# Gated token-mixing block with sixteen-expert feed-forward and per-token embedding gate

A Trainium2 kernel in Tile, and a series of changes to it. Each change is traced through the code, then its result is given.

Four mixing branches are gated, merged and projected on the tensor engine, with operands split into high and low parts mostly by the scalar and vector engines. A router then selects 64 rows for each of sixteen experts. Experts 0 to 13 run in one loop and experts 14 and 15 after it, and most of their weights stream in by `sp.dma_start` into tiles that `place` takes in turn from the pools `ring` (3 slots) and `big` (7 slots). The embedding gate reads eight resident tiles `WG`, scaled once by `g3`, in `base` for all rows and in `finish_gate` for the rows of the last two experts. Tracked reads and writes order the engines, and a tile gets its slot at its first write, once an earlier holder's last reader is done.

## The inputs

The reference program's inputs, by name, type and shape:

~~~text
x: float32 [1, 512, 1024]
p: float32 [1, 1, 512, 256]
norm1_g: float32 [1, 1024]
w_in: float32 [1, 1024, 6304]
b_gate: float32 [1, 4096]
hy_conv_w: float32 [1, 3, 768]
hy_conv_b: float32 [1, 768]
hf_w1: float32 [1, 33, 64]
hf_b1: float32 [1, 64]
hf_freq: float32 [1, 2, 64]
hf_w2: float32 [1, 64, 64]
hf_b2: float32 [1, 64]
hf_w3: float32 [1, 64, 1024]
hy_skip: float32 [1, 2, 256]
q_norm_g: float32 [1, 256]
w_uq: float32 [1, 256, 384]
kv_norm_g: float32 [1, 128]
w_ukv: float32 [1, 128, 512]
rpb: float32 [1, 4, 15, 31]
w_br: float32 [1, 4, 256, 1024]
w_out: float32 [1, 1024, 1024]
norm2_g: float32 [1, 1024]
w_router: float32 [1, 1024, 16]
w_e_gate: float32 [1, 16, 1024, 1024]
w_e_up: float32 [1, 16, 1024, 1024]
w_e_down: float32 [1, 16, 1024, 1024]
norm3_g: float32 [1, 1024]
w_ple_gate: float32 [1, 1024, 1024]
w_ple_proj: float32 [1, 256, 1024]
final_g: float32 [1024]
~~~

## The kernel

This version passes the check below. Parts that the changes do not touch are left out, as marked.

~~~python
import math
from contextlib import ExitStack, contextmanager, nullcontext
import numpy as np
import concourse.bass as bass
from concourse import mybir
F32 = mybir.dt.float32
F32R = mybir.dt.float32r
I32 = mybir.dt.int32
U32 = mybir.dt.uint32
AF = mybir.ActivationFunctionType
ALU = mybir.AluOpType
AX = mybir.AxisListType
PSUM = bass.MemoryType.PSUM
DRAM = bass.MemoryType.DRAM
D = 1024
T = 512
R, C = 8, 64
EPS = 1e-6
NEG = -1.0e30
TWO_PI_1 = 6.28125
TWO_PI_2 = float(np.float32(2 * math.pi - 6.28125))
TWO_PI_3 = float(np.float32(2 * math.pi - 6.28125 - float(np.float32(2 * math.pi - 6.28125))))
MAGIC = 12582912.0
PI_CLAMP = 3.1415925
TP = np.arange(T)
NAT = (TP % R) * C + TP // R
PAR = np.array([r * C + 2 * c2 + par for par in range(2) for c2 in range(32) for r in range(8)])
BIG = 14
HEAP = 26
MB = 11
NP = 14
LP = 100
FN = (2, 4)
XW = (1, 5, 7)
PW = (3,)
KS = 4
WARM = 4
SOLO = (14, 15)
NEARLY = 8
SM = {}
def _smalls_layout():
    off = 0
    for name, n in (("g1", 8), ("bg", 32), ("cw0", 6), ("cw1", 6), ("cw2", 6), ("cb", 6), ("sk", 4), ("qg", 2),
                    ("kg", 1), ("g3", 8), ("g2", 8), ("fr0", 1), ("fr1", 1), ("fb1", 1), ("fb2", 1)):
        SM[name] = (off, n)
        off += n
    return off
NSM = _smalls_layout()
def shape_constants():
    f = np.arange(256)
    c = {}
    tok = PAR.reshape(4, 128)
    ang = 2 * np.pi * (f[None, None, :] + 0.5) * tok[:, :, None] / 1024.0
    c["c_ht"] = np.concatenate([np.cos(ang), np.sin(ang)], axis=2)
    fi = f.reshape(2, 128)
    ai = 2 * np.pi * (fi[:, :, None] + 0.5) * PAR[None, None, :] / 1024.0
    c["c_hi"] = np.stack([np.cos(ai), np.sin(ai)], axis=2) / 512.0
# ... lines 58 to 73 left out
    c["c_rope"] = np.stack([np.tile(co, (4, 1)), np.tile(si, (4, 1))], axis=1)
# ... lines 75 to 97 left out
    c["c_nat"] = np.tile(NAT[None, :], (128, 1))
    return {k: np.ascontiguousarray(v, dtype=np.float32) for k, v in c.items()}
def layouts(inp):
# ... lines 101 to 129 left out
    o["w_out"] = a["w_out"][0].reshape(4, 2, 128, 2, 512).transpose(3, 0, 2, 1, 4).reshape(8, 128, 1024)
    sm = np.zeros((128, NSM), np.float32)
    def put(name, v):
        off, n = SM[name]
        v = np.asarray(v).reshape(n, -1).T
        sm[:v.shape[0], off:off + n] = v
    put("g1", a["norm1_g"][0])
    put("bg", a["b_gate"][0])
# ... lines 138 to 142 left out
    put("kg", a["kv_norm_g"][0])
    put("g3", a["norm3_g"][0])
    put("g2", a["norm2_g"][0])
    put("fr0", a["hf_freq"][0, 0])
    put("fr1", a["hf_freq"][0, 1])
    put("fb1", a["hf_b1"][0])
    put("fb2", a["hf_b2"][0])
    o["sm"] = sm
    o["hf_w1"] = a["hf_w1"][0]
    o["hf_w2"] = a["hf_w2"][0]
# ... lines 153 to 157 left out
    gate, up = (a[k][0].reshape(16, 8, 128, 1024) for k in ("w_e_gate", "w_e_up"))
    o["w_gu"] = np.concatenate([gate, up], axis=3)
    o["w_dn"] = a["w_e_down"][0].reshape(16, 4, 2, 128, 1024).transpose(0, 1, 3, 2, 4).reshape(16, 4, 128, 2048)
    o["w_ple_gate"] = a["w_ple_gate"][0].reshape(8, 128, 1024)
    o["w_ple_proj"] = a["w_ple_proj"][0].reshape(2, 128, 1024)
    o["pT"] = a["p"][0, 0][NAT].T.reshape(2, 128, T).transpose(1, 0, 2)
# ... lines 164 to 166 left out
def in_order(tc, nc, mark, engine):
    last, on = None, False
    for i in list(nc.cur_bb.bb.instructions):
        if on and i.engine == engine:
            if last is not None:
                tc.add_manual_dep(i, last.name, mybir.DependencyInfo(
                    mybir.DependencyClass.NoSync, mybir.DependencyReason.DATA), reason="in order")
            last = i
        on = on or i is mark
def body(tc, nc, A, out):
    with ExitStack() as ctx:
        _body(ctx, tc, nc, A, out)
def _body(ctx, tc, nc, A, out):
    act, dve, pool, pe, sp = nc.scalar, nc.vector, nc.gpsimd, nc.tensor, nc.sync
    p0 = ctx.enter_context(tc.tile_pool(name="p0", bufs=1))
    dram = ctx.enter_context(tc.tile_pool(name="dram", bufs=1, space=DRAM))
    psum = ctx.enter_context(tc.tile_pool(name="psum", bufs=1, space=PSUM))
    NBANK = {"mm": 2, "pj": 1, "y": 1, "b": 2, "t": 2}
    def ps(tag):
        return psum.tile([128, 512], F32, name=f"ps_{tag}", tag=tag, bufs=NBANK[tag])
    sm = p0.tile([128, NSM], F32, name="sm")
    act.dma_start(sm, A["sm"])
    ident = p0.tile([128, 128], F32, name="ident")
    ones = p0.tile([128, 1], F32, name="ones")
    dve.memset(ones, 1.0)
    rfil = p0.tile([128, 4], F32, name="rfil")
    tiny = ctx.enter_context(tc.tile_pool(name="tiny", bufs=1))
    rbs = p0.tile([128, 512], F32, name="rbs")
    def S(name, i=0):
        o, n = SM[name]
        return sm[:, o + i:o + i + 1]
    act.activation(rfil[:, 0:1], ones, AF.Sin, scale=ones)
    dve.memset(rbs, 0.0)
    warm = ps("y")
    for i in range(WARM):
        pe.matmul(warm, rbs[:, 0:128], rbs, start=True, stop=True)
    hbg = p0.tile([128, 32], F32, name="hbg")
    dve.tensor_scalar(hbg, sm[:, SM["bg"][0]:SM["bg"][0] + 32], 0.5, None, op0=ALU.mult)
    def small(n, tag, dt=F32, bufs=8):
        return tiny.tile([128, 16], dt, name=tag, tag=tag, bufs=bufs)[:, :n]
    def rows(ap, b):
        return bass.AP(tensor=ap.tensor, offset=ap.offset + b * 16 * D, ap=[[D, 16], [C * D, 8], [1, D]])
    def rstd(v, scale, out=None, tag="r"):
        n = v.shape[1]
        ve = small(n, tag + "v", bufs=2)
        dve.tensor_scalar(ve, v, scale, EPS, op0=ALU.mult, op1=ALU.add)
        i = small(n, tag + "i", I32, bufs=2)
        dve.tensor_scalar(i, ve.bitcast(I32), 1, None, op0=ALU.arith_shift_right)
        dve.tensor_scalar(i, i, -1.0, 1597463007.0, op0=ALU.mult, op1=ALU.add)
        if n == 1:
            dve.tensor_scalar(ve, ve, -0.5, None, op0=ALU.mult)
        y = i.bitcast(F32)
        t = small(n, tag + "t", bufs=2)
        for it in range(3):
            if n == 1:
                dve.scalar_tensor_tensor(t, y, ve, y, op0=ALU.mult, op1=ALU.mult)
            else:
                dve.tensor_mul(t, y, y)
                dve.scalar_tensor_tensor(t, t, -0.5, ve, op0=ALU.mult, op1=ALU.mult)
            y2 = y if it < 2 else out if out is not None else small(n, tag + "o", bufs=2)
            dve.scalar_tensor_tensor(y2, t, 1.5, y, op0=ALU.add, op1=ALU.mult)
            y = y2
        return y
    def row_bcast(r, tag="b"):
        p = ps(tag)
        for b in range(4):
            pe.matmul(p[:, b * 128:(b + 1) * 128], r[:, b:b + 1].to_broadcast([128, 128]), ident,
                      start=True, stop=True)
        return p
    ring = ctx.enter_context(tc.tile_pool(name="ring", bufs=3))
    mpool = ctx.enter_context(tc.tile_pool(name="mp", bufs=1))
    def MT(name, dt=F32):
        return mpool.tile([128, 512], dt, name=name, tag="m", bufs=MB)
    def YT(name, dt=F32R):
        return mpool.tile([128, 512], dt, name=name, tag="y", bufs=8)
    ctxL = ctx.enter_context(ExitStack())
    ctxR = ctx.enter_context(ExitStack())
    hpool = ctxL.enter_context(tc.tile_pool(name="hT", bufs=1))
    wsp = ctxL.enter_context(tc.tile_pool(name="wsplit", bufs=2))
    gp = ctxL.enter_context(tc.tile_pool(name="gp", bufs=1))
    rb = ctxL.enter_context(tc.tile_pool(name="rb", bufs=4))
    ctxB = ctxR.enter_context(ExitStack())
    pin = ctxB.enter_context(tc.tile_pool(name="pin", bufs=8, side="right"))
    heap = ctxB.enter_context(tc.tile_pool(name="heap", bufs=HEAP, side="right"))
    def H(name, dt=F32):
        return heap.tile([128, 512], dt, name=name, tag="h")
    def PIN(name):
        return pin.tile([128, 512], F32, name=name, tag="p")
    def U_():
        return gp.tile([128, 528], F32, name="U", tag="U", bufs=2)
    wq = {}
    spare = []
    def room():
        if not spare:
            t = ring.tile([128, 2048], F32, name="w", tag="w")
            spare.extend([t[:, 0:1024], t[:, 1024:2048]])
        return spare.pop(0)
    def wload(key, src):
        t = room()
        sp.dma_start(t, src)
        wq[key] = t
    def wsplit(key):
        raw = wq.pop(key)
        hi = wsp.tile([128, 1024], F32R, name="whi", tag="whi")
        act.copy(hi, raw)
        lo = wsp.tile([128, 1024], F32R, name="wlo", tag="wlo")
        (pool if key in PW else dve).tensor_sub(lo, raw, hi.bitcast(F32))
        return hi, lo
    def split(name, v, alloc=H, eng=dve):
        n, w = v.shape
        hi = (YT if name == "ht" else alloc)(name + "h", F32R)[0:n, 0:w]
        lo = (YT if name == "P" else MT if name == "M" else alloc)(name + "l", F32R)[0:n, 0:w]
        act.copy(hi, v)
        eng.tensor_sub(lo, v, hi.bitcast(F32))
        return hi, lo
    def mms(p, w, ws, m, ms, start, stop):
        mm3(p, w[0][:, ws], w[1][:, ws], m[0][:, ms], m[1][:, ms], start, stop)
# ... lines 284 to 289 left out
    hhi = [hpool.tile([128, 512], F32R, name=f"hhi{k}") for k in range(8)]
    hlo = [hpool.tile([128, 512], F32R, name=f"hlo{k}") for k in range(8)]
    xt_ = []
    for k in range(8):
        t = PIN("xk")
        sp.dma_start(t, A["xT"][:, k])
        if k in XW:
            wload(XW.index(k), A["w_in"][XW.index(k)])
        xt_.append(t)
    w01 = []
    for k in range(8):
        act.activation(hhi[k], xt_[k], AF.Copy, scale=S("g1", k))
        dve.scalar_tensor_tensor(hlo[k], xt_[k], S("g1", k), hhi[k].bitcast(F32), op0=ALU.mult, op1=ALU.subtract)
        if k == 1:
            w01.append(wsplit(0))
# ... lines 305 to 307 left out
    for k in range(8):
        s2 = H("sq")
        act.activation(s2, xt_[k], AF.Square)
        if sq is None:
            sq = s2
        else:
            dve.tensor_add(sq, sq, s2)
    w3 = [H("w3a"), H("w3b")]
    for o in range(2):
        sp.dma_start(w3[o][0:64], A["hf_w3"][:, o * 512:(o + 1) * 512])
    win = []
    for i in range(4):
        t = YT("win", F32)
        sp.dma_start(t, A["c_win"][:, i])
        win.append(t)
    ht = []
    for i in range(4):
        t = H("ht")
        sp.dma_start(t, A["c_ht"][i])
        ht.append(t)
    for m in range(3, 6):
# ... lines 329 to 333 left out
    def sin_layer(p, fr, fb):
        a = H("sa")[0:64]
        dve.tensor_scalar(a, p, S(fb)[0:64], S(fr)[0:64], op0=ALU.add, op1=ALU.mult)
        k = H("sk")[0:64]
        dve.tensor_scalar(k, a, 1.0 / (2 * math.pi), MAGIC, op0=ALU.mult, op1=ALU.add)
        dve.tensor_scalar(k, k, MAGIC, None, op0=ALU.subtract)
        for c in (TWO_PI_1, TWO_PI_2, TWO_PI_3):
            dve.scalar_tensor_tensor(a, k, -c, a, op0=ALU.mult, op1=ALU.add)
        dve.tensor_scalar(a, a, PI_CLAMP, -PI_CLAMP, op0=ALU.min, op1=ALU.max)
        act.activation(a, a, AF.Sin)
        return a
    def mm3(p, whi, wlo, mhi, mlo, start, stop):
        pe.matmul(p, whi, mhi, start=start, stop=False)
        pe.matmul(p, whi, mlo, start=False, stop=False)
        pe.matmul(p, wlo, mhi, start=False, stop=stop)
    def proj(whi, wlo, tag="mm"):
        p = ps(tag)
        for k in range(8):
            s = slice(k * 128, (k + 1) * 128)
            mm3(p, whi[:, s], wlo[:, s], hhi[k], hlo[k], k == 0, k == 7)
        return p
    def proj_in(m, dst, view=None):
        p = proj(*(w01[m] if m < 3 else wsplit(m)), "pj" if m == 2 else "mm")
        if view is None:
            dve.tensor_mul(dst, p, rbs)
        else:
            dve.tensor_mul(view(dst), p.rearrange("p (c a r) -> p a c r", a=2, r=8),
                           rbs.rearrange("p (c a r) -> p a c r", a=2, r=8))
    UC = []
    for m in range(6):
        U = U_()
# ... lines 365 to 391 left out
    for i in range(4):
# ... lines 393 to 399 left out
        P_, M_, Q_ = H("P"), H("M"), H("Q")
# ... lines 401 to 414 left out
    KR, KI = [], []
# ... lines 416 to 498 left out
    Y = {}
    @contextmanager
    def later(n):
        c = tc.cur_priority
        tc.cur_priority = c + n
        yield
        if n:
            tc.cur_priority = c
    def put_y(n, c, t):
        hi = YT("yh")
        act.copy(hi, t)
        lo = YT("yl")
        dve.tensor_sub(lo, t, hi.bitcast(F32))
        Y[n, c] = hi, lo
# ... lines 513 to 526 left out
    M = [MT(f"M{d}") for d in range(8)]
    first = [True] * 8
    def gates(n):
        wbr = []
        for d in range(8):
            wload(("g", n, d), A["w_in"][18 + n * 8 + d])
            t = rb.tile([128, 256], F32, name="wb", tag="wb")
            sp.dma_start(t, A["w_br"][n * 8 + d])
            wbr.append(t)
        for d in range(8):
            bh = rb.tile([128, 256], F32R, name="bh", tag="bh", bufs=2)
            act.copy(bh, wbr[d])
            bl = rb.tile([128, 256], F32R, name="bl", tag="bl", bufs=2)
            dve.tensor_sub(bl, wbr[d], bh.bitcast(F32))
            p = proj(*wsplit(("g", n, d)))
            g = gp.tile([128, 512], F32, name="sg", tag="sg", bufs=3)
            dve.tensor_mul(g, p, rbs)
            act.activation(g, g, AF.Tanh, bias=hbg[:, n * 8 + d:n * 8 + d + 1], scale=0.5)
            q = ps("pj")
            for c in range(2):
                s = slice(c * 128, (c + 1) * 128)
                mm3(q, bh[:, s], bl[:, s], Y[n, c][0], Y[n, c][1], c == 0, c == 1)
            if first[d]:
                dve.scalar_tensor_tensor(M[d], g, 1.0, q, op0=ALU.add, op1=ALU.mult)
                first[d] = False
            else:
                dve.scalar_tensor_tensor(g, g, 1.0, q, op0=ALU.add, op1=ALU.mult)
                dve.tensor_add(M[d], M[d], g)
# ... lines 555 to 557 left out
    for i in range(2):
        sp.dma_start(rpb[i].rearrange("p (h m) -> p h m", h=2), A["rpb"][:, 2 * i:2 * i + 2])
    mk = [H("mk0"), H("mk1")]
    sp.dma_start(mk[0][:, 0:448], A["c_mask"][:, 0:448])
    sp.dma_start(mk[1][:, 0:192], A["c_mask"][:, 448:640])
    BM = {}
    for typ, (m0, nk, mt, mo) in enumerate(((64, 192, 0, 0), (0, 256, 0, 192), (0, 192, 1, 0))):
# ... lines 565 to 591 left out
    KB = ((0, 24, 0), (8, 32, 1), (24, 32, 1), (40, 24, 2))
    PIECES = (((0, 64, 0, 0), (64, 192, 1, 0)), ((0, 128, 1, 0), (128, 256, 2, 0)),
# ... lines 594 to 641 left out
    for i in range(2):
        t = H("rope")
        sp.dma_start(t, A["c_rope"][:, i])
        rope.append(t)
    wuq = []
    for k in range(2):
        t = H("wuq")
        sp.dma_start(t, A["w_uq"][:, k])
        wuq.append(split("wuq", t))
    wukv = H("wukv")
    sp.dma_start(wukv, A["w_ukv"])
    wukv = split("wukv", wukv)
    cs_, sq_ = [], []
# ... lines 655 to 691 left out
    for m in range(4):
# ... lines 693 to 695 left out
        if m < 2:
            act.copy(qT[2 * m][0:64], p[0:64])
            act.copy(qT[2 * m + 1][0:64], p[64:128])
        else:
            t = H("qpe")
            dve.tensor_mul(t, p, rope[m - 2])
# ... lines 702 to 710 left out
    V = [H("V0"), H("V1")]
# ... lines 712 to 718 left out
    for pair in range(2):
        PT = {}
        for hh in range(2):
            h = 2 * pair + hh
            q_, k_ = split("qT", qT[h][0:96], eng=dve), split("kT", kT[h][0:96], eng=dve)
            Pq = []
            for b in range(4):
# ... lines 726 to 732 left out
                sm_ = small(1, "msm", bufs=4)
                act.activation(t, p, AF.Exp, bias=nm, scale=sc, accum_out=sm_)
                ri = small(1, "mri", bufs=4)
                dve.reciprocal(ri, sm_)
# ... lines 737 to 756 left out
    for i in range(4):
        t = H("ft")
        sp.dma_start(t, A["c_ft"][i])
        ft.append(split("ft", t))
    c64 = H("c64")
    sp.dma_start(c64[:, 0:256], A["c_c64"])
    c64 = split("c64", c64[:, 0:256])
    ut = []
# ... lines 765 to 800 left out
    xr = ctx.enter_context(tc.tile_pool(name="xr", bufs=1, side="right", reuse_waits="tile"))
    X = [xr.tile([128, D], F32, name=f"X{b}") for b in range(4)]
    nat = xr.tile([128, T], F32, name="nat")
    ia = xr.tile([128, 32], F32, name="ia")
    iap = xr.tile([128, 8], F32, name="iap")
    iai = xr.tile([128, 8], I32, name="iai")
    wr = xr.tile([128, 8, 16], F32, name="wr")
    wo = ctxR.enter_context(tc.tile_pool(name="wo", bufs=8, side="right", reuse_waits="tile"))
    def load_out(half):
        r_ = []
        for kp in range(4):
            wload("o", A["w_out"][half * 4 + kp])
            raw = wq.pop("o")
            for kk in range(2):
                r = raw[:, kk * 512:(kk + 1) * 512]
                hi = wo.tile([128, 512], F32R, name="woh", tag="woh")
                act.copy(hi, r)
                lo = wo.tile([128, 512], F32R, name="wol", tag="wol")
                dve.tensor_sub(lo, r, hi.bitcast(F32))
                r_.append((hi, lo))
        return r_
    gates(2)
    gates(1)
    for b in range(4):
        sp.dma_start(X[b], rows(A["x"], b))
    wout = [load_out(0)]
    ctxL.close()
    xl = ctx.enter_context(tc.tile_pool(name="xl", bufs=1, reuse_waits="tile"))
    def XH(name, dt=F32):
        return xl.tile([128, 512], dt, name=name, tag="x", bufs=8)
    xT = [[XH("xT"), XH("xT")] for b in range(4)]
    xe = xl.tile([128, D], F32, name="xe")
    grow = xl.tile([128, D], F32, name="grow")
    same = xl.tile([128, 64], F32, name="same")
    one = xl.tile([128, 128], F32, name="one")
    e6 = [xl.tile([128, 64], F32, name=f"e6{i}") for i in range(2)]
    WG = [xl.tile([128, D], F32, name=f"WG{k}") for k in range(8)]
    zp = ctx.enter_context(tc.tile_pool(name="zp", bufs=4, reuse_waits="tile"))
    h2d = dram.tile([T, D], F32, name="h2d")
    def ZT(name):
        return zp.tile([128, D], F32, name=name, tag="z")
    pT = ZT("pT")
    wpp = [ZT("wpp") for k in range(2)]
    def bcast_row(t, ap):
        act.dma_start(t, bass.AP(tensor=ap.tensor, offset=ap.offset, ap=[[0, 128], [1, D]]))
    MG = []
    for d in range(8):
        hi = YT(f"Mh{d}")
        act.activation(hi, M[d], AF.Copy, scale=0.5)
        lo = MT("Ml", F32R)
        dve.scalar_tensor_tensor(lo, M[d], 0.5, hi.bitcast(F32), op0=ALU.mult, op1=ALU.subtract)
        MG.append((hi, lo))
    wout.append(load_out(1))
    act.dma_start(wr, A["w_router"])
    act.dma_start(pT, A["pT"].rearrange("p k t -> p (k t)"))
# ... lines 856 to 862 left out
    lgw = [xl.tile([128, 64], F32, name=f"lgw{i}") for i in range(2)]
    for i in range(2):
        dve.memset(lgw[i], 0.0)
    h2 = [rbs, MT("h2")]
    def last_rows(h):
        s = slice(h * 512, (h + 1) * 512)
        dve.scalar_tensor_tensor(h2[h], X[3][:, s], r2[:, 3:4], grow[:, s], op0=ALU.mult, op1=ALU.mult)
        act.dma_start(rows(h2d[:], 3)[:, :, s], h2[h])
# ... lines 871 to 874 left out
    def sumsq(t, acc, junk):
        act.activation(junk, t, AF.Square, accum_out=acc)
    for half in range(2):
        s = slice(half * 512, (half + 1) * 512)
        for b in range(4):
# ... lines 880 to 894 left out
            if half == 1:
# ... lines 896 to 909 left out
                sm_ = small(1, "rsm", bufs=2)
                act.activation(lg, l_, AF.Exp, bias=mx, scale=r, accum_out=sm_)
                ri = small(1, "rri", bufs=2)
                dve.reciprocal(ri, sm_)
# ... lines 914 to 921 left out
    big = ctx.enter_context(tc.tile_pool(name="big", bufs=BIG // 2, side="right", reuse_waits="tile"))
# ... lines 923 to 932 left out
    idf = xe[0:64, 448:576]
    twice = [idx[r].rearrange("p (i k) -> p i k", i=1).to_broadcast([32, 2, 64]) for r in (slice(0, 32), slice(32, 64))]
    dve.tensor_copy(idf[0:32].rearrange("p (i k) -> p i k", i=2), twice[0])
    dve.tensor_scalar(idf[32:64].rearrange("p (i k) -> p i k", i=2), twice[1], 256.0, None, op0=ALU.add)
# ... lines 937 to 953 left out
                       pv[r, 0].rearrange("p (a b) -> p a b", b=2)[:, :, par])
    dve.tensor_tensor(ia[:, 16:32], tv[:, 1, 0], pv[:, 1], op=ALU.max)
    dve.tensor_add(ia[:, 0:16], d, pv[:, 0])
    for par in range(2):
        r = slice(par * 64, (par + 1) * 64)
        cast = dve.tensor_copy(iap[r], ia[r, 0:16].rearrange("p (a b) -> p a b", b=2)[:, :, par])
    for b in range(3):
        hb = ZT("h2")
        dve.scalar_tensor_tensor(hb, X[b], r2[:, b:b + 1], grow, op0=ALU.mult, op1=ALU.mult)
        act.dma_start(rows(h2d[:], b), hb)
    with tc.issue_after(last.ins):
        last_rows(1)
    dst = [small(1, f"dst{i}", bufs=1) for i in range(2)]
    dsti = [small(1, f"dsti{i}", I32, bufs=1) for i in range(2)]
    for i, e in enumerate(SOLO):
        dve.tensor_scalar(dst[i], ia[:, e:e + 1], 2.0, None, op0=ALU.mult)
        dve.tensor_scalar(dst[i][64:128], dst[i][64:128], 1.0, None, op0=ALU.add)
        dve.tensor_copy(dsti[i], dst[i])
    for k in range(8):
        sp.dma_start(WG[k], A["w_ple_gate"][k])
        act.activation(WG[k], WG[k], AF.Copy, scale=S("g3", k))
    def parts(hi, lo, v, eng=dve):
        act.copy(hi, v)
        eng.tensor_sub(lo, v, hi.bitcast(F32))
    def xpart(b, i):
        p = ps("t")
        for k in range(4):
            pe.transpose(p[:, k * 128:(k + 1) * 128], X[b][:, (4 * i + k) * 128:(4 * i + k + 1) * 128], ident)
        xps[b, i] = MT("xTh", F32R), YT("xTl")
        parts(*xps[b, i], p)
    nsplit = 0
    def gsplit(k, h, eng=dve):
        nonlocal nsplit
        if nsplit < 2:
            gh_.append((MT if nsplit else XH)("gh", F32R))
            gl_.append((MT if nsplit else XH)("gl", F32R))
        hi, lo = gh_[nsplit % 2], gl_[nsplit % 2]
        nsplit += 1
        parts(hi, lo, WG[k][:, h * 512:(h + 1) * 512], eng)
        return hi, lo
    xps, Z, zb = {}, [], {}
    def base(i, k0, k1):
        bp, h = divmod(i, 2)
        if k0 == 0:
            zb[i] = [ps("b"), ps("b")]
            if h == 0:
                z = place()
                Z.extend([z[:, 0:1024], z[:, 1024:2048]])
        for k in range(k0, k1):
            gh, gl = gsplit(k, h)
            for j in range(2):
                hi, lo = xps[2 * bp + j, k // 4]
                t = slice((k % 4) * 128, (k % 4 + 1) * 128)
                mm3(zb[i][j], hi[:, t], lo[:, t], gh, gl, k == 0, k == 7)
        if k1 == 8:
            for j in range(2):
                act.copy(Z[2 * bp + j][:, h * 512:(h + 1) * 512], zb[i][j])
    gh_, gl_ = [], []
    n_w = 0
    def place():
        nonlocal n_w
        n_w += 1
        if n_w % (BIG // 2 + 3) < 3:
            t = ring.tile([128, 2048], F32, name="w", tag="w")
        else:
            t = big.tile([128, 2048], F32, name="w2", tag="w2")
        return t
    def wtile(src):
        t = place()
        sp.dma_start(t, src)
        return t[:, 0:1024], t[:, 1024:2048]
    ys = [MT("ys"), MT("ys")]
    sg = XH("sg")
    hd = XH("hd").rearrange("p (a b c) -> p a b c", a=4, b=2)
    def fetch(j):
        return pool.indirect_dma_start(out=xe, out_offset=None, in_=h2d[:],
                                       in_offset=bass.IndirectOffsetOnAxis(ap=iai[:, j:j + 1], axis=0))
    def turn(j):
        r_ = []
        for i in range(2):
            p = ps("t")
            for k in range(4):
                c = slice((4 * i + k) * 128, (4 * i + k + 1) * 128)
                pe.transpose(p[:, k * 128:(k + 1) * 128], xe[:, c], ident)
            t = XH("xt")
            act.copy(t, p)
            r_.append(t)
        return r_
    def halves(t):
        return [t[:, 0:512], t[:, 512:1024]]
    def early(k):
        if k < 2:
            return [XH("we"), XH("we")]
        if k < 4:
            return [YT("we", F32), YT("we", F32)]
        return [MT("we"), MT("we")]
    def load(e):
        wg, wu, wd = [], [], []
        for k in range(8):
            if e == 1 and k == 0:
                for i, w in enumerate((wg, wu)):
                    w.append([YT("we", F32) for h in range(2)])
                    for h in range(2):
                        c = i * 1024 + h * 512
                        sp.dma_start(w[0][h], A["w_gu"][e, k, :, c:c + 512])
            else:
                for w, t in zip((wg, wu), wtile(A["w_gu"][e, k])):
                    w.append(halves(t))
        for k in range(8):
            if e == 0 and k < NEARLY:
                wd.append(early(k))
                for h in range(2):
                    c = (k % 2) * 1024 + h * 512
                    sp.dma_start(wd[k][h], A["w_dn"][e, k // 2, :, c:c + 512])
            elif k % 2 == 0:
                wd.extend(halves(w) for w in wtile(A["w_dn"][e, k // 2]))
        return wg, wu, wd
    def up_part(e, xts, w2, acc, k0, k1):
        for k in range(k0, k1):
            x = xts[k // 4][:, (k % 4) * 128 + (e % 2) * 64:(k % 4) * 128 + (e % 2 + 1) * 64]
            for t, w in zip(acc, w2):
                for h in range(2):
                    pe.matmul(t[h * 64:(h + 1) * 64], x, w[k][h], start=k == 0, stop=k == 7)
    def gated(acc):
        act.activation(sg, acc[0], AF.Silu)
        dve.tensor_mul(sg, sg, acc[1])
    def up(e, xts):
        wg, wu, wd = load(e)
        acc = ps("mm"), ps("mm")
        up_part(e, xts, (wg, wu), acc, 0, 8)
        gated(acc)
        return wd
    def paired(y, lt, w, k0=0, k1=8, order=range(8)):
        for n, k in list(enumerate(order))[k0:k1]:
            for h in range(2):
                pe.matmul(y[h * 64:(h + 1) * 64], lt[:, k % 4, k // 4, :], w[k][h],
                          start=n == 0, stop=n == 7)
    def hidden():
        p = ps("t")
        for k in range(4):
            pe.transpose(p[:, k * 128:(k + 1) * 128], sg[:, k * 128:(k + 1) * 128], ident)
        act.copy(hd.rearrange("p a b c -> p (a b c)"), p)
    def down(e, wd):
        y = ps("y")
        paired(y, hd, wd)
        if e >= NP:
            return y
        r = slice((e % 2) * 64, (e % 2 + 1) * 64)
        for h in range(2):
            hs = slice(h * 64, (h + 1) * 64)
            act.activation(ys[h][r], y[hs], AF.Copy, scale=ia[hs, 16 + e:17 + e])
    def scatter(s_, hi, lo, add):
        for b in range(4):
            for h in range(2):
                p = ps(("b", "pj", "b", "y")[(2 * b + h) % 4])
                t = s_[:, b * 128:(b + 1) * 128]
                pe.matmul(p, t, hi[h], start=True, stop=False)
                pe.matmul(p, t, lo[h], start=False, stop=True)
                s = slice(h * 512, (h + 1) * 512)
                dve.tensor_add(add[b][:, s], add[b][:, s], p)
    def spread(j):
        sel = MT("sel", F32R)
        dve.tensor_scalar(sel, nat, iap[:, j:j + 1], None, op0=ALU.is_equal)
        yh, yl = [[MT("yh", F32R) for h in range(2)] for i in range(2)]
        for h in range(2):
            parts(yh[h], yl[h], ys[h])
        scatter(sel, yh, yl, X)
    def half(t, q, h):
        if h:
            dve.tensor_scalar(t, q, 0.5, None, op0=ALU.mult)
        else:
            act.activation(t, q, AF.Copy, scale=0.5)
    def project(blocks):
        for b in blocks:
            for h in range(2):
                q = ps(("pj", "y")[h])
                for k in range(2):
                    pe.matmul(q, pT[:, k * 512 + b * 128:k * 512 + (b + 1) * 128],
                              wpp[k][:, h * 512:(h + 1) * 512], start=k == 0, stop=k == 1)
                half(pp[b][h], q, 0)
    def project_rows():
        pg = MT("pg")
        pool.indirect_dma_start(out=pg[:, 0:256], out_offset=None, in_=A["p"],
                                in_offset=bass.IndirectOffsetOnAxis(ap=iai[:, 7:8], axis=0))
# ... lines 1138 to 1149 left out
    def embed():
        for i in range(2):
            r = slice(i * 64, (i + 1) * 64)
            with tc.issue_after(cast.ins):
                for j in range(2):
                    dve.tensor_copy(one[r, j * 64:(j + 1) * 64], ident[r, r])
        p = ps("t")
        for i, e in enumerate(SOLO):
            v = p[:, i * 64:(i + 1) * 64]
            pe.matmul(v, ia[0:64, e:e + 1].to_broadcast([64, 128]), ident[0:64, 0:64], start=True, stop=True)
            dve.tensor_scalar(e6[i], v, iap[:, 6:7], None, op0=ALU.is_equal)
        dve.tensor_scalar(same, p[:, 64:128], ia[:, 14:15], None, op0=ALU.is_equal)
    def gather():
        s1, sT = MT("s1"), MT("sT", F32R)
        dve.tensor_scalar(s1, nat, iap[:, 7:8], None, op0=ALU.is_equal)
        p = ps("t")
# ... lines 1166 to 1169 left out
        for b in range(4):
            t = sT[:, b * 128:(b + 1) * 128]
            for h in range(2):
                hi, lo = MT("xh", F32R), MT("xl", F32R)
                parts(hi, lo, X[b][:, h * 512:(h + 1) * 512])
                pe.matmul(q[h], t, hi, start=b == 0, stop=False)
                pe.matmul(q[h], t, lo, start=False, stop=b == 3)
        for i in range(2):
            for h in range(2):
                (dve.tensor_copy if h else act.copy)(xg[i][h * 64:(h + 1) * 64], q[h][i * 64:(i + 1) * 64])
    def spread_rows(m, y, t):
        q = ps("b")
        for h in range(2):
            pe.matmul(q[h * 64:(h + 1) * 64], m[h], y[h], start=True, stop=True)
        dve.tensor_add(t, t, q)
    def row_sums(v, tag, junk):
        a = small(2, tag + "a", bufs=2)
        for i in range(2):
            s = slice(i * 256, (i + 1) * 256)
            sumsq(v[:, s], a[:, i:i + 1], junk[:, s])
        return a
    def row_rstd(a, tag):
        q = ps("t")
        for i in range(2):
            pe.matmul(q[:, 0:1], one, a[:, i:i + 1], start=i == 0, stop=i == 1)
        return rstd(q[:, 0:1], 1.0 / D, tag=tag)
    def finish_start(x_, xgT, junk):
        for i in range(2):
            p = ps("t")
            s = slice(i * 256, (i + 1) * 256)
            for k in range(2 * i, 2 * i + 2):
                pe.transpose(p[:, k * 128:(k + 1) * 128], x_[:, k * 128:(k + 1) * 128], ident)
            act.copy(xgT[:, s], p[:, s])
        return row_sums(x_, "u", junk)
    def finish_factor(a):
        r = row_rstd(a, "u")
        dve.tensor_scalar(r, r, 0.5, None, op0=ALU.mult)
        return r
    def finish_gate(c, xgT, k0, k1):
        paired(c, xgT.rearrange("p (a b c) -> p a b c", a=4, b=2), [halves(w) for w in WG], k0, k1,
               (0, 4, 1, 5, 2, 6, 3, 7))
    def finish_gated(i, x_, c, r, zg, junk):
        for s in (slice(0, 256), slice(256, 512)):
            act.activation(zg[:, s], c[:, s], AF.Tanh, scale=r)
            dve.scalar_tensor_tensor(zg[:, s], zg[:, s], 1.0, ppg[i][:, s], op0=ALU.add, op1=ALU.mult)
            dve.tensor_add(x_[:, s], x_[:, s], zg[:, s])
        a = row_sums(x_, "w", junk)
        dve.tensor_mul(x_, x_, fin)
        return a
    def finish_end(x_, a):
        dve.tensor_scalar(x_, x_, row_rstd(a, "w"), None, op0=ALU.mult)
# ... lines 1221 to 1226 left out
    for e in range(NP):
        wd = up(e, xts)
        if e % 2 == 0 and e:
            spread(e // 2 - 1)
        if e in (2, 3):
            pp[e - 2] = [YT("PP", F32) for i in range(2)]
            project((e - 2,))
        if e == 1:
            ppg = [rbs, MT("ppg")]
            project_rows()
        if e == 10:
            with tc.issue_after(g.ins):
                embed()
        if e == 12:
            xg = [MT("xg") for i in range(2)]
            gather()
        hidden()
        if e % 2:
            nxt = turn(e // 2 + 1)
        else:
            g = fetch(e // 2 + 1)
        down(e, wd)
        if e % 2:
            xts = nxt
    wg, wu, wd = load(14)
    acc = ps("mm"), ps("mm")
    up_part(14, xts, (wg, wu), acc, 0, 2)
# ... lines 1254 to 1264 left out
    base(0, 4, 8)
    y = down(14, wd)
    y14, xgT = xe[:, 0:512], xe[:, 512:1024]
    act.activation(y14, y, AF.Copy, scale=ia[:, 30:31])
    dve.tensor_add(xg[0], xg[0], y14)
    fin = MT("fin")
    for h in range(2):
        hs = slice(h * 64, (h + 1) * 64)
# ... lines 1273 to 1277 left out
    spread_rows([same[0:64], same[64:128]], [y14[0:64], y14[64:128]], xg[1])
    a14 = finish_start(xg[0], xgT, y14)
    for b in range(2, 4):
        xpart(b, 0)
    wd = up(15, xts)
    r14 = finish_factor(a14)
    for b in range(2, 4):
# ... lines 1285 to 1287 left out
    base(2, 4, 8)
    y = down(15, wd)
    xgT2, zg2 = XH("xgT"), XH("zg")
    for i in range(2):
        s = slice(i * 256, (i + 1) * 256)
        dve.scalar_tensor_tensor(xg[1][:, s], y[:, s], ia[:, 31:32], xg[1][:, s], op0=ALU.mult, op1=ALU.add)
    c14 = ps("pj")
    finish_gate(c14, xgT, 0, 8)
    a15 = finish_start(xg[1], xgT2, zg2)
    a14 = finish_gated(0, xg[0], c14, r14, y14, xgT)
    base(3, 0, 4)
    r15 = finish_factor(a15)
# ... lines 1300 to 1314 left out
    for b in range(4):
        s4 = small(2, "s4", bufs=2)
        for h in range(2):
            s = slice(h * 512, (h + 1) * 512)
            z = Z[b][:, s]
            act.activation(z, z, AF.Tanh, scale=r3[:, b:b + 1])
            dve.scalar_tensor_tensor(z, z, 1.0, pp[b][h], op0=ALU.add, op1=ALU.mult)
            dve.tensor_add(X[b][:, s], X[b][:, s], z)
# ... lines 1323 to 1326 left out
        for h in range(2):
            s = slice(h * 512, (h + 1) * 512)
            dve.scalar_tensor_tensor(X[b][:, s], X[b][:, s], r4, gfb[h], op0=ALU.mult, op1=ALU.mult)
        sp.dma_start(rows(out, b), X[b])
    for i in range(2):
        pool.indirect_dma_start(out=out.rearrange("t (h d) -> (t h) d", h=2),
                                out_offset=bass.IndirectOffsetOnAxis(ap=dsti[i], axis=0), in_=xg[i], in_offset=None)
_OUT = "out_0_dram"
def kernel(**inputs):
# ... lines 1336 to 1340 left out
    for name, v in layouts(inputs).items():
        key = f"in_{name}_dram"
        arrays[key] = v
        aps[name] = nc.dram_tensor(key, v.shape, mybir.dt.from_np(v.dtype), kind="ExternalInput").ap()
    out = nc.dram_tensor(_OUT, (T, D), F32, kind="ExternalOutput").ap()
# ... lines 1346 to 1350 left out
~~~

## The check

Each version is built for the chip and then run in the instruction-level simulator with its race detector on. The run must end, and the outputs must be finite and agree with the reference within bounds. A version can fail by a data race (a PSUM bank conflict among them), a semaphore race, a deadlock, NaN or inf, wrong values, a read of memory that it has not written, or a refusal by the build. The simulator fills memory that was never written with NaN and refuses most reads of bytes that still belong to an earlier tile. Tile gives a tile its slot at its first write; tiles of one tag take their slots in the order in which the code first writes them, while other ready work may be reordered; a deadlock over slots is found when the kernel is built.

## Change 1, to the kernel above

~~~diff
--- before.py
+++ after.py
@@ -36,7 +36,9 @@
 KS = 4
 WARM = 4
 SOLO = (14, 15)
-NEARLY = 8
+AGAIN = ((1, 0), (2, 2), (2, 3))
+N_ALL = 14 * 12 - 8 + 8 + 4
+TAIL = (4, 5, 6) + 6 * (7,) + (7,) + (4, 5, 6) + 5 * (7,)
 SM = {}
 def _smalls_layout():
     off = 0
@@ -834,7 +836,7 @@
     same = xl.tile([128, 64], F32, name="same")
     one = xl.tile([128, 128], F32, name="one")
     e6 = [xl.tile([128, 64], F32, name=f"e6{i}") for i in range(2)]
-    WG = [xl.tile([128, D], F32, name=f"WG{k}") for k in range(8)]
+    wgp = ctx.enter_context(tc.tile_pool(name="wgp", bufs=4, reuse_waits="tile"))
     zp = ctx.enter_context(tc.tile_pool(name="zp", bufs=4, reuse_waits="tile"))
     h2d = dram.tile([T, D], F32, name="h2d")
     def ZT(name):
@@ -969,12 +971,9 @@
         dve.tensor_scalar(dst[i], ia[:, e:e + 1], 2.0, None, op0=ALU.mult)
         dve.tensor_scalar(dst[i][64:128], dst[i][64:128], 1.0, None, op0=ALU.add)
         dve.tensor_copy(dsti[i], dst[i])
-    for k in range(8):
-        sp.dma_start(WG[k], A["w_ple_gate"][k])
-        act.activation(WG[k], WG[k], AF.Copy, scale=S("g3", k))
-    def parts(hi, lo, v, eng=dve):
+    def parts(hi, lo, v):
         act.copy(hi, v)
-        eng.tensor_sub(lo, v, hi.bitcast(F32))
+        dve.tensor_sub(lo, v, hi.bitcast(F32))
     def xpart(b, i):
         p = ps("t")
         for k in range(4):
@@ -982,16 +981,18 @@
         xps[b, i] = MT("xTh", F32R), YT("xTl")
         parts(*xps[b, i], p)
     nsplit = 0
-    def gsplit(k, h, eng=dve):
+    def gsplit(k, h):
         nonlocal nsplit
         if nsplit < 2:
             gh_.append((MT if nsplit else XH)("gh", F32R))
             gl_.append((MT if nsplit else XH)("gl", F32R))
         hi, lo = gh_[nsplit % 2], gl_[nsplit % 2]
         nsplit += 1
-        parts(hi, lo, WG[k][:, h * 512:(h + 1) * 512], eng)
+        v = WG[k][:, h * 512:(h + 1) * 512]
+        act.activation(hi, v, AF.Copy, scale=S("g3", k))
+        dve.scalar_tensor_tensor(lo, v, S("g3", k), hi.bitcast(F32), op0=ALU.mult, op1=ALU.subtract)
         return hi, lo
-    xps, Z, zb = {}, [], {}
+    xps, Z, zb, WG = {}, [], {}, []
     def base(i, k0, k1):
         bp, h = divmod(i, 2)
         if k0 == 0:
@@ -1013,11 +1014,12 @@
     def place():
         nonlocal n_w
         n_w += 1
-        if n_w % (BIG // 2 + 3) < 3:
-            t = ring.tile([128, 2048], F32, name="w", tag="w")
-        else:
-            t = big.tile([128, 2048], F32, name="w2", tag="w2")
-        return t
+        pos = (n_w - 1) % 14 if n_w <= N_ALL else TAIL[n_w - N_ALL - 1]
+        if pos < 4:
+            return wgp.tile([128, 2048], F32, name="w3", tag="w3")
+        if pos < 7:
+            return ring.tile([128, 2048], F32, name="w", tag="w")
+        return big.tile([128, 2048], F32, name="w2", tag="w2")
     def wtile(src):
         t = place()
         sp.dma_start(t, src)
@@ -1050,18 +1052,24 @@
     def load(e):
         wg, wu, wd = [], [], []
         for k in range(8):
-            if e == 1 and k == 0:
+            if (e, k) in AGAIN:
+                T_ = YT if e == 1 else MT
                 for i, w in enumerate((wg, wu)):
-                    w.append([YT("we", F32) for h in range(2)])
+                    w.append([T_("we", F32) for h in range(2)])
                     for h in range(2):
                         c = i * 1024 + h * 512
-                        sp.dma_start(w[0][h], A["w_gu"][e, k, :, c:c + 512])
+                        sp.dma_start(w[k][h], A["w_gu"][e, k, :, c:c + 512])
             else:
                 for w, t in zip((wg, wu), wtile(A["w_gu"][e, k])):
                     w.append(halves(t))
+        if e == 14:
+            for i in range(4):
+                t = place().rearrange("p (k d) -> p k d", k=2)
+                sp.dma_start(t, A["w_ple_gate"][2 * i:2 * i + 2].rearrange("k p d -> p k d"))
+                WG.extend([t[:, 0], t[:, 1]])
         for k in range(8):
-            if e == 0 and k < NEARLY:
-                wd.append(early(k))
+            if e == 0 or (e == 1 and k >= 6):
+                wd.append([YT("we", F32), YT("we", F32)] if e else early(k))
                 for h in range(2):
                     c = (k % 2) * 1024 + h * 512
                     sp.dma_start(wd[k][h], A["w_dn"][e, k // 2, :, c:c + 512])
@@ -1193,13 +1201,15 @@
         for i in range(2):
             pe.matmul(q[:, 0:1], one, a[:, i:i + 1], start=i == 0, stop=i == 1)
         return rstd(q[:, 0:1], 1.0 / D, tag=tag)
+    g3 = sm[:, SM["g3"][0]:SM["g3"][0] + 8].rearrange("p (b a c) -> p a b c", b=2, c=1)
     def finish_start(x_, xgT, junk):
         for i in range(2):
             p = ps("t")
             s = slice(i * 256, (i + 1) * 256)
             for k in range(2 * i, 2 * i + 2):
                 pe.transpose(p[:, k * 128:(k + 1) * 128], x_[:, k * 128:(k + 1) * 128], ident)
-            act.copy(xgT[:, s], p[:, s])
+            dve.tensor_mul(*(v[:, s].rearrange("p (a b c) -> p a b c", a=2, b=2) for v in (xgT, p)),
+                           g3[:, 2 * i:2 * i + 2].to_broadcast([128, 2, 2, 64]))
         return row_sums(x_, "u", junk)
     def finish_factor(a):
         r = row_rstd(a, "u")
~~~

The change replaces eight resident pre-scaled `WG` tiles with raw `w_ple_gate` tiles loaded in `load(14)` through a rotation over `wgp`, `ring` and `big`, and applies `g3` in `gsplit` and `finish_start`. Two things are to be checked: whether the `g3` view in `finish_start` lines up with the chunk order `paired` reads from `xgT`, and whether no `TAIL` placement needs a slot that `WG` still holds.

Column `k` of `g3` in `sm` belongs to chunk `k`, and `"p (b a c) -> p a b c"` with `b=2` puts column `4b + a` at `[a, b]`. `paired` reads chunk `k` from `lt[:, k % 4, k // 4, :]`, so `a = k % 4` and `b = k // 4` select column `k`. Pass `i` covers `a = 2i, 2i + 1` in all three operands. `WG` is raw, so the factor enters `finish_gate` once, and `gsplit` applies it once to its own copy.

Experts 0 to 13 call `place` 168 times less three for `AGAIN`, four for expert 0 and one for expert 1, which is 160. `load(14)` adds eight, so `WG` is calls 169 to 172, positions 0 to 3, all four `wgp` slots.

No `TAIL` entry is below 4. Calls 173–175 and 183–185 share three `ring` slots, and `down(14, wd)` frees the first three. Calls 176 to 182, one of them a `Z` tile, fill the seven `big` slots. Expert 14's down and expert 15's up products free six for calls 186 to 190, so no `TAIL` tile waits for a slot of `WG`.

Verdict: it passes the check.

Result: the version passed the check.

## Change 2, on top of change 1

~~~diff
--- before.py
+++ after.py
@@ -36,9 +36,9 @@
 KS = 4
 WARM = 4
 SOLO = (14, 15)
-AGAIN = ((1, 0), (2, 2), (2, 3))
+AGAIN = ((1, 0), (2, 0), (2, 1))
 N_ALL = 14 * 12 - 8 + 8 + 4
-TAIL = (4, 5, 6) + 6 * (7,) + (7,) + (4, 5, 6) + 5 * (7,)
+TAIL = (7, 8, 9, 10, 11, 12, 13, 0, 1, 2, 7, 8, 9, 10, 0, 1, 2, 11)
 SM = {}
 def _smalls_layout():
     off = 0
@@ -1015,10 +1015,10 @@
         nonlocal n_w
         n_w += 1
         pos = (n_w - 1) % 14 if n_w <= N_ALL else TAIL[n_w - N_ALL - 1]
-        if pos < 4:
+        if pos < 3:
+            return ring.tile([128, 2048], F32, name="w", tag="w")
+        if pos < 7:
             return wgp.tile([128, 2048], F32, name="w3", tag="w3")
-        if pos < 7:
-            return ring.tile([128, 2048], F32, name="w", tag="w")
         return big.tile([128, 2048], F32, name="w2", tag="w2")
     def wtile(src):
         t = place()
~~~

The change gives positions 0 to 2 of `place` to `ring` and 3 to 6 to `wgp`, rewrites `TAIL`, and moves expert 2's `MT` chunks to 0 and 1. Two things are to be checked: whether the `ring` tiles that `TAIL` gives `load(15)` can get slots while `WG` is live until its last `finish_gate`, and whether the `MT` tiles for `AGAIN` get slots without a circular wait.

The `WG` tiles are `place` calls 169 to 172, and `(n_w - 1) % 14` gives them positions 0 to 3: three in `ring`, all of its `bufs=3`, and one in `wgp`. Four down tiles of expert 14 and the first `Z` tile follow, so `load(15)` begins at call 178 and its chunk 2 is call 180. `TAIL[7]` is 0, a `ring` tile.

Its DMA waits for a slot of `WG`. Those slots free after the last `finish_gate`, which needs `xgT2`. `finish_start(xg[1], xgT2, zg2)` fills that after `y` of `down(15, wd)` is added to `xg[1]`. `down` needs `gated(acc)`, and `acc` needs chunk 2. With 3 of 3 slots held, the circle is closed. The `ring` calls 187 to 189 stand behind call 180 in the same tag.

The `MT` tiles for `(2, 0), (2, 1)` number eight of `MB = 11`. `ys` and `ppg` keep three, and the readers of expert 0's `early` tiles and of `pg` stand before `load(2)`, so that place holds. The build finds the deadlock at `ring`.

Verdict: it deadlocks.

Result: the version deadlocked.

~~~text
DeadlockException: Deadlock detected!
Tile w_6819 (needed by I-6820, InstDMACopy from kernel.py::1025) is waiting for a slot of tag 'w' (without tag= or offset=, a tile's tag is its name) of pool 'ring' (bufs=3); all of that tag's slots are held by w_6471, w_6473, w_6475.
If the tiles on a line above must be live at the same time, raise bufs= for their tag or give some of them another tag.
  line 1356, in kernel: with _tile.TileContext(nc) as tc:
~~~

## Change 3, on top of change 1

~~~diff
--- before.py
+++ after.py
@@ -36,7 +36,7 @@
 KS = 4
 WARM = 4
 SOLO = (14, 15)
-AGAIN = ((1, 0), (2, 2), (2, 3))
+AGAIN = ((1, 0), (2, 0), (2, 1))
 N_ALL = 14 * 12 - 8 + 8 + 4
 TAIL = (4, 5, 6) + 6 * (7,) + (7,) + (4, 5, 6) + 5 * (7,)
 SM = {}
@@ -1015,10 +1015,10 @@
         nonlocal n_w
         n_w += 1
         pos = (n_w - 1) % 14 if n_w <= N_ALL else TAIL[n_w - N_ALL - 1]
-        if pos < 4:
+        if pos < 3:
+            return ring.tile([128, 2048], F32, name="w", tag="w")
+        if pos < 7:
             return wgp.tile([128, 2048], F32, name="w3", tag="w3")
-        if pos < 7:
-            return ring.tile([128, 2048], F32, name="w", tag="w")
         return big.tile([128, 2048], F32, name="w2", tag="w2")
     def wtile(src):
         t = place()
~~~

The change gives positions 0 to 2 of `place` to `ring` and 3 to 6 to `wgp`, keeps `TAIL`, and moves expert 2's `MT` chunks to 0 and 1. Two things are to be checked: whether the `MT` tiles for `AGAIN` get slots without a circular wait, and whether the `wgp` slots left beside `WG` suffice for the `TAIL` entries 4, 5 and 6.

The pairs `(2, 0), (2, 1)` take 2 chunks × 2 operands × 2 halves, eight `MT` tiles of `MB = 11`. Two slots stay with `ys` and one with `ppg`, which leaves eight. Their earlier holders are expert 0's `early` tiles, read by `down(0)`, and `pg`, a local of `project_rows()` at expert 1. Both stand before `load(2)` in the code and read nothing of it. The five tiles of `spread(0)` come after and take slots that expert 2's up product frees, and that product does not read `X`. No circle forms.

`WG` is calls 169 to 172, positions 0 to 3: three in `ring` and one in `wgp`. `TAIL` has no entry below 3, so nothing asks for `ring` again.

Entries 4, 5 and 6 now name `wgp`, where three slots remain. Calls 173 to 175 are down tiles of expert 14. Calls 183 to 185 are chunks 5 to 7 of expert 15 and take the slots that `down(14, wd)` releases. Three slots serve three tiles at a time without waiting for `WG`.

Verdict: it passes the check.

Result: the version passed the check.

## Change 4, on top of change 3

~~~diff
--- before.py
+++ after.py
@@ -38,7 +38,7 @@
 SOLO = (14, 15)
 AGAIN = ((1, 0), (2, 0), (2, 1))
 N_ALL = 14 * 12 - 8 + 8 + 4
-TAIL = (4, 5, 6) + 6 * (7,) + (7,) + (4, 5, 6) + 5 * (7,)
+TAIL = (7, 8, 9, 10, 11, 12, 13, 0, 1, 2, 7, 8, 9, 10, 0, 1, 2, 11)
 SM = {}
 def _smalls_layout():
     off = 0
@@ -1015,10 +1015,10 @@
         nonlocal n_w
         n_w += 1
         pos = (n_w - 1) % 14 if n_w <= N_ALL else TAIL[n_w - N_ALL - 1]
-        if pos < 3:
+        if pos < 4:
+            return wgp.tile([128, 2048], F32, name="w3", tag="w3")
+        if pos < 7:
             return ring.tile([128, 2048], F32, name="w", tag="w")
-        if pos < 7:
-            return wgp.tile([128, 2048], F32, name="w3", tag="w3")
         return big.tile([128, 2048], F32, name="w2", tag="w2")
     def wtile(src):
         t = place()
~~~

The change gives positions 0 to 3 of `place` to `wgp` and 4 to 6 to `ring`, and rewrites `TAIL` to use positions 0 to 2 and 7 to 13. Two things are to be checked: whether the `big` entries of `TAIL` leave both `Z` tiles their slots to the end, and whether its `wgp` entries can get slots while `WG` is still to be read.

`TAIL` names `big` twelve times. Calls 173 to 176 are expert 14's down tiles, 177 is the first `Z` tile, and 178 and 179 are chunks 0 and 1 of expert 15: seven tiles for seven slots. `down(14, wd)` frees four for calls 183 to 186. Chunks 0 and 1, once read, free two, and the second `Z` tile, call 190, takes one. Both `Z` tiles have slots, so `big` holds.

The `WG` tiles are calls 169 to 172, positions 0 to 3, and fill all four slots of `wgp`. Chunk 2 of `load(15)` is call 180, and `TAIL[7]` is 0, a fifth `wgp` tile.

Its DMA waits until `WG` is read for the last time. That `finish_gate` needs `xgT2`, which `finish_start(xg[1], xgT2, zg2)` fills after `y = down(15, wd)` is added to `xg[1]`. `down` needs `gated(acc)`, and `acc` needs chunk 2. The circle closes with 4 of 4 slots held. Calls 181, 182 and 187 to 189 also name `wgp` and stand behind call 180.

Verdict: it deadlocks.

Result: the version deadlocked.

~~~text
DeadlockException: Deadlock detected!
Tile w3_6819 (needed by I-6820, InstDMACopy from kernel.py::1025) is waiting for a slot of tag 'w3' (without tag= or offset=, a tile's tag is its name) of pool 'wgp' (bufs=4); all of that tag's slots are held by w3_6471, w3_6473, w3_6475, w3_6477.
If the tiles on a line above must be live at the same time, raise bufs= for their tag or give some of them another tag.
  line 1356, in kernel: with _tile.TileContext(nc) as tc:
~~~

## Change 5, on top of change 3

~~~diff
--- before.py
+++ after.py
@@ -1014,12 +1014,11 @@
     def place():
         nonlocal n_w
         n_w += 1
-        pos = (n_w - 1) % 14 if n_w <= N_ALL else TAIL[n_w - N_ALL - 1]
-        if pos < 3:
-            return ring.tile([128, 2048], F32, name="w", tag="w")
-        if pos < 7:
-            return wgp.tile([128, 2048], F32, name="w3", tag="w3")
-        return big.tile([128, 2048], F32, name="w2", tag="w2")
+        if n_w % (BIG // 2 + 3) < 3:
+            t = ring.tile([128, 2048], F32, name="w", tag="w")
+        else:
+            t = big.tile([128, 2048], F32, name="w2", tag="w2")
+        return t
     def wtile(src):
         t = place()
         sp.dma_start(t, src)
~~~

The change makes `place` choose between `ring` and `big` by `n_w` modulo ten, so that `wgp`, `N_ALL` and `TAIL` no longer steer it. Two things are to be checked: whether the `big` slots left suffice for the remaining loads, and whether the `ring` tiles of `load(15)` can get slots before `finish_gate` reads `WG` for the last time.

`n_w % (BIG // 2 + 3) < 3` is a test modulo ten. The `WG` tiles are calls 169 to 172, residues 9, 0, 1 and 2: one in `big`, three in `ring`. `load(15)` is calls 178 to 189. Its chunks 5 to 7 and four down tiles are calls 183 to 189, residues 3 to 9, seven `big` tiles. With one slot kept by `WG`, six remain even before a `Z` tile is counted, so call 189 finds none until expert 15's up product reads chunk 5. That shortage would clear with that product.

The product needs chunk 2 first. Chunk 2 is call 180, residue 0, a `ring` tile, and `WG` holds 3 of 3 `ring` slots. They free after the last `finish_gate`, which needs `xgT2`. `finish_start(xg[1], xgT2, zg2)` fills it after `y = down(15, wd)` is added to `xg[1]`. `down` needs `gated(acc)`, and `acc` needs chunk 2. The circle is closed at `ring`, and the last down tile stays without a `big` slot behind it.

Verdict: it deadlocks.

Result: the version deadlocked.

~~~text
DeadlockException: Deadlock detected!
Tile w_6819 (needed by I-6820, InstDMACopy from kernel.py::1024) is waiting for a slot of tag 'w' (without tag= or offset=, a tile's tag is its name) of pool 'ring' (bufs=3); all of that tag's slots are held by w_6473, w_6475, w_6477.
Tile w2_6837 (needed by I-6838, InstDMACopy from kernel.py::1024) is waiting for a slot of tag 'w2' (without tag= or offset=, a tile's tag is its name) of pool 'big' (bufs=7); all of that tag's slots are held by w2_6471, w2_6825, w2_6827, w2_6829, w2_6831, w2_6833, w2_6835.
If the tiles on a line above must be live at the same time, raise bufs= for their tag or give some of them another tag.
  line 1355, in kernel: with _tile.TileContext(nc) as tc:
~~~
